# A change to a kernel

A Trainium2 kernel in Tile. Each change is traced through the code before it is run; then its result is given, and at the end why.

## The inputs

From the reference program:

~~~python
D_MODEL = 1024
BATCH = 1
SEQ = 512
DEPTH = 2
GRID_W = 64
CTX_LEN = 256
N_BRANCH = 4
BRANCH_W = 512
HY_CH = 512
HY_ORDER = 2
HY_BANDS = 16
HY_EMB = 1 + 2 * HY_BANDS
HY_FFN = 64
HY_MIN_DECAY = 3.07
HY_MAX_DECAY = 15.35
GA_HEADS = 4
GA_KV = 2
GA_HD = 128
ML_HEADS = 4
ML_HD = 128
ML_CHUNK = 64
ML_GATES = 2 * 2 * ML_HEADS
WA_HEADS = 8
WA_KV = 2
WA_HD = 64
WINDOW = 128
Q_BLOCK = 128
ROPE_BASE = 10000.0
D_FF = 4 * D_MODEL
EPS = 1e-6
NEG_INF = -1e30
HY_COLS = 3 * HY_CH
GA_COLS = (GA_HEADS + 2 * GA_KV) * GA_HD
ML_COLS = 4 * ML_HEADS * ML_HD + ML_GATES
WA_COLS = (WA_HEADS + 2 * WA_KV) * WA_HD
GATE_COLS = N_BRANCH * D_MODEL
N_IN = HY_COLS + GA_COLS + ML_COLS + WA_COLS + GATE_COLS
kernel_name = "hybrid_parallel_gated_diffusion_block"
_first_inputs = setup_inputs
_narrow_inputs = setup_inputs
~~~

The reference program's inputs, by name, type and shape:

~~~text
x: float32 [1, 512, 1024]
c: float32 [1, 1024]
ctx: float32 [1, 256, 1024]
c_ctx: float32 [1024]
w_mod: float32 [2, 1024, 6144]
b_mod: float32 [2, 6144]
ln1_g: float32 [2, 1024]
ln2_g: float32 [2, 1024]
w_in: float32 [2, 1024, 9488]
hy_conv_w: float32 [2, 3, 1536]
hy_conv_b: float32 [2, 1536]
hy_pe_w1: float32 [2, 33, 64]
hy_pe_b1: float32 [2, 64]
hy_freq: float32 [2, 2, 64]
hy_pe_w2: float32 [2, 64, 64]
hy_pe_b2: float32 [2, 64]
hy_pe_w3: float32 [2, 64, 2048]
hy_decay: float32 [2, 2048]
hy_skip: float32 [2, 2, 512]
ga_q_g: float32 [2, 128]
ga_k_g: float32 [2, 128]
ml_conv_w: float32 [2, 3, 1024]
ml_conv_b: float32 [2, 1024]
ml_gate_b: float32 [2, 16]
ml_norm_g: float32 [2, 512]
wa_sink: float32 [2, 8]
w_up: float32 [2, 4, 512, 1024]
w_out: float32 [2, 1024, 1024]
mlp_w1: float32 [2, 1024, 4096]
mlp_b1: float32 [2, 4096]
mlp_w2: float32 [2, 4096, 1024]
mlp_b2: float32 [2, 1024]
final_g: float32 [1024]
~~~

## The kernel

This version passes the check below. Parts that the changes do not touch are left out, as marked.

~~~python
import itertools
import math
from collections import deque
from contextlib import ExitStack
import numpy as np
import concourse.bass as bass
import concourse.tile as tile
from concourse import mybir
from concourse._compat import with_exitstack
F32 = mybir.dt.float32
F32R = mybir.dt.float32r
BF16 = mybir.dt.bfloat16
I32 = mybir.dt.int32
AF = mybir.ActivationFunctionType
ALU = mybir.AluOpType
AX = mybir.AxisListType
PSUM = bass.MemoryType.PSUM
DRAM = bass.MemoryType.DRAM
P = 128
D = 1024
KD = D // P
SEQ = 512
CTX = 256
TOT = SEQ + CTX
DEPTH = 2
EPS = 1e-6
NEG = -1e30
# ... lines 28 to 34 stand in the diff
     "mla": 3, "mlb": 3.5, "mlc": 1.7, "mld": 4.0, "mlh": 5.0, "ml1": 1.0, "ml2": 5.5, "ml3": 2.5, "hy1": 3.0, "hy2": 1.6, "hy3": 4.5, "hy4": 3.75, "hy5": 3.0,
     "sp1": 3.0, "sp2": 2.5, "sp3": 1.33, "sp4": 0.5, "eager": 1, "hold": 0.5, "lr": 7.0, "gr": 5.0, "lw": 7.0, "x0": 9.0, "x2": 18.0, "x3": 5.9, "ns": 2.3, "nm": 3.0, "n1": 2.5, "lm": 0, "ni": 1.5}
MAGIC = 12582912.0
class Unit:
    def __init__(self, lab, body, pre=None, kind=None, end=False, after=0.0):
        self.lab, self.body, self.pre, self.kind, self.end, self.after = lab, body, pre, kind, end, after
        self.loaded = False
VROWS = [
    ("b_mod", 48), ("ln1_g", 8), ("ln2_g", 8), ("hy_conv_w", 36), ("hy_conv_b", 12), ("hy_skip", 8),
    ("ml_conv_w", 24), ("ml_conv_b", 8), ("ml_norm_g", 4), ("mlp_b1", 32), ("mlp_b2", 8),
    ("ga_q_g", 1), ("ga_k_g", 1),
]
def host_constants():
    f8, f4 = np.float64, np.float32
    c = {"ident": np.eye(P, dtype=f4)}
    s = np.arange(P)[:, None]
    rel = np.arange(3 * P)[None, :] - P
    c["mask_m"] = np.where(np.abs(s - rel) <= P, 0.0, NEG).astype(f4)[:, np.r_[0:P, 2 * P : 3 * P]]
    pos = np.arange(SEQ)
    row, col = (pos // 64).astype(f4), (pos % 64).astype(f4)
    for nm, hd in (("ga", 128), ("wa", 64)):
        q = hd // 4
        inv = (np.float32(10000.0) ** (-np.arange(q, dtype=f4) / f4(q))).astype(f4)
        cos, sin = np.zeros((P, SEQ), f4), np.zeros((P, SEQ), f4)
# ... lines 59 to 64 left out
    for n in (SEQ, CTX):
        N = 2 * n
        b0 = np.arange(n // 2)
        if n == SEQ:
# ... lines 69 to 74 left out
        cuts = [(0, 4), (2, 4), (1, 2)] if n == SEQ else [(0, 2), (1, 2)]
# ... lines 76 to 89 left out
    return {k: np.ascontiguousarray(v) for k, v in c.items()}
@with_exitstack
def hybrid_block(ctx: ExitStack, tc: tile.TileContext, I, C, out, dbg=None, stop=None):
# ... lines 93 to 102 left out
    cnt, ph, clk, last, busy = [0], ["pre"], [0.0], [None], [False]
    def uid(s):
        cnt[0] += 1
        return f"{ph[0]}__{s}_{cnt[0]}"
    def slot(dt=F32, name="s"):
        return sp.tile([P, TOT], dt, tag="t", name=uid(name), bufs=NT)
    def big(dt=F32, name="s"):
        return sp.tile([P, 1024], dt, tag="s", name=uid(name), bufs=NS)
# ... lines 111 to 124 left out
    def acc_tile(segs, filler=False):
# ... lines 126 to 163 left out
    def in_order(ins, cost):
        after(ins, last[0])
        last[0] = ins
        clk[0] += cost
# ... lines 168 to 200 left out
    for l, n in ((0, SEQ), (0, CTX), (1, SEQ)):
# ... lines 202 to 208 left out
    def load_vectors(l):
        vt = cp.tile([P, 256], F32, tag=f"vec{l}", name=f"vec{l}")
        raw = []
        def loads(early, eng):
            if not raw:
                raw.extend([slot(name="vraw"), slot(name="vraw")])
                nc.gpsimd.memset(raw[1][:, :P], 0.0)
            for nm, k in VROWS:
# ... lines 217 to 225 left out
                while o < k:
# ... lines 227 to 249 left out
    def load(src):
        raw = rawtile().rearrange("p (k n) -> p k n", k=4)
        if callable(src):
# ... lines 253 to 260 left out
    def proj(pieces, halves, mov):
        last_ = len(halves) - 1
        for x, half in enumerate(halves):
# ... lines 264 to 266 left out
            for t0, n, ap in pieces:
                for a, c in [(t0, n)] if n <= 512 else [(t0, 512), (t0 + 512, n - 512)]:
                    ps, q = ap[:, a - t0 : a - t0 + c], slice(a, a + c)
                    for k in range(4):
                        bH, bL = mov(4 * x + k)
                        mm(ps, H[:, k, :], bH[:, q], x == 0 and k == 0, False)
                        mm(ps, H[:, k, :], bL[:, q], False, False)
                    for k in range(4):
                        mm(ps, L[:, k, :], mov(4 * x + k)[0][:, q], False, x == last_ and k == 3)
                    yield 0.0
    def now(g):
        for lat in g:
            clk[0] += lat or 0.0
# ... lines 280 to 322 left out
    def mod_block(l, vt, j):
# ... lines 324 to 346 left out
        lab = f"mod{l}"
        us = [Unit(lab, body(b, x), pre(b, x), "r", end=x == 1) for b in range(4) for x in range(2)]
        return us, Unit(lab, finish(), end=True)
# ... lines 350 to 358 left out
    def rms_cols(xs, a, t0, n):
# ... lines 360 to 362 left out
        for k in range(1, KD):
# ... lines 364 to 367 left out
            else:
                parts.append(s2)
# ... lines 370 to 382 left out
    def norm_piece(xs, a, piece, made, done, sc, sh, hH, hL):
        while piece not in made:
# ... lines 385 to 388 left out
    def norm_mod(xs, segs, pbf, sc, sh, hH, hL, ready=lambda x: True):
# ... lines 390 to 392 left out
        def turn(e, ins):
            after(ins, tail.get(e))
            tail[e] = ins
        A, V, G = nc.scalar, nc.vector, nc.gpsimd
        for x in range(2):
            while not ready(x):
                yield 0.3
            for t0, n in segs:
                q, v = slice(t0, t0 + n), 0 if t0 < SEQ else 1
# ... lines 402 to 407 left out
                def first(k):
                    if k % 4 == 3:
                        turn("P", G.tensor_tensor(T[k][:, q], xs[k][:, q], pc[:, q], ALU.mult))
                    else:
                        turn("V", V.scalar_tensor_tensor(T[k][:, q], xs[k][:, q], col(sc, k), pc[:, q] if x else pb, ALU.mult, ALU.mult))
# ... lines 413 to 423 left out
                first(4 * x + 3)
                first(4 * x)
                first(4 * x + 1)
                second(4 * x)
                first(4 * x + 2)
# ... lines 429 to 454 left out
    def filter_hidden(l, n, eng):
# ... lines 456 to 467 left out
        yield max(6.0, 17.0 - clk[0])
# ... lines 469 to 476 left out
    hidden, sines, begun = {}, {}, set()
    def spectrum_inputs(l, n):
        kt = n // P
        tabs = []
        for nm in ("fc", "fs"):
# ... lines 482 to 484 left out
            tabs.append(tv)
# ... lines 486 to 499 left out
    def filter_spectrum(l, n, inputs):
        kt, nb = n // P, n // 256
        h2, sd = hidden[l, n], spec[l, n]
        tabs, rs, parts, fetch, ahead = inputs
# ... lines 504 to 566 left out
                        tt(kk[:, m * 256 : m * 256 + 256], pe[:, 0:256], od[:, :256], op)
                        put(kk[:, m * 256 : m * 256 + 256], ri, m)
                    if ri:
                        yield WT["sp3"]
            tt(acc[:, 0:256], acc[:, 0:256], acc[:, 256:512], ALU.add)
            pc = pf1()
            for c in range(2):
                mm(pc[:, c : c + 1], acc[:, c * P : (c + 1) * P], ones, True, True)
            r0 = o * 4 + hf * 2
            rsqrt_cols(rs[:, r0 : r0 + 2], pc[:, 0:2], 2)
            yield WT["sp4"]
    def filters(l, ns):
        for n in ns:
            wait = filter_hidden(l, n, nc.scalar if l == 0 and n == SEQ else nc.sync)
            next(wait)
            yield 0.0
            if n == SEQ:
                yield from wait
                while l not in begun:
                    yield 0.5
            inputs = spectrum_inputs(l, n)
            yield 9.0
            yield from wait
# ... lines 590 to 595 stand in the diff
            return [load((lambda raw, x=x: permute(raw, x)) if permute else wcols(w, x)) for x in range(2)]
        while busy[0]:
            yield 0.4
        busy[0] = True
        ahead = weights(*specs[0])
        if paired:
            second = weights(*specs[1])
        yield LEAD
        for i, (col, segs, permute, use) in enumerate(specs):
            W = ahead
            if paired and i < 2:
                if i == 0:
                    Ws = W, second
                    ps2 = [acc_tile(t[1]) for t in specs[:2]]
                    yield from paired(ps2, Ws, mov)
                else:
                    ahead = weights(*specs[2])
                use(ps2[i])
                continue
            if i + 1 < len(specs):
                ahead = weights(*specs[i + 1])
            ps = acc_tile(segs)
            yield from proj(ps, W, mov)
            use(ps)
        busy[0] = False
    def by_halves(ps, W, mov):
        for x in range(2):
            for a in range(2):
                yield from proj(ps[a], [None] * x + [W[a][x]] + [None] * (1 - x), mov)
    def by_pieces(pieces, done):
        def f(ps, W, mov):
            for t0, n in pieces:
                while (t0, n) not in done:
                    yield 0.3
                for a in range(2):
                    yield from proj([(t0, n, cutout(ps[a], t0, n))], W[a], mov)
        return f
    def cutout(ps, t0, n):
        b0, _, ap = next(p for p in ps if p[0] <= t0 and t0 + n <= p[0] + p[1])
# ... lines 635 to 644 left out
    def window_branch(l, vt, mov, segs, ymk, late, paired):
# ... lines 646 to 684 left out
        full = [LAT, CTXS]
        nblk = 6 if CTXS in segs else 4
# ... lines 687 to 699 left out
        yield from intake(l, [(WA0 + 640, full, None, lambda ps: evac(vs, ps)), (WA0 + 512, full, None, use_k), query(0)], mov, paired)
# ... lines 701 to 712 left out
        def next_query(j):
            yield from intake(l, [query(j)], mov)
            yield WT["waq"]
            Q[j] = stack_q(rope2(*Q[j], segs), segs)
        def step(j, i, r):
# ... lines 718 to 720 left out
                    if i < 4:
                        k0, k1 = max(0, (i - 1) * P), min(SEQ, (i + 2) * P)
# ... lines 723 to 727 left out
                    for c0, c1, a, b in ([(w0, 512, k0, k1)] if nb else []) + [(512, TOT, SEQ, TOT)]:
# ... lines 729 to 746 left out
                    PT = slot(name="wpt")
                    if r == 0:
                        nc.scalar.copy(PT[:, :o], px[:, :o])
                    else:
                        nc.vector.tensor_copy(PT[:, :o], px[:, :o])
                    PTs[j, i, r] = PT
                    if r == 0:
                        return
                    yield WT["wa2"]
                    while (j, i, 0) not in PTs:
                        yield 0.3
                    if i == 0:
                        Y[j] = ymk(j)
                    py = p1()
                    pts = [PTs.pop((j, i, x)) for x in range(2)]
                    ktile = [k0 // P + b for b in range(nb // P)] + [4, 5]
                    for b, kt_ in enumerate(ktile):
                        for x in range(2):
                            mm(py[64 * x : 64 * x + 64, 0:P], V[:, kt_ * P + 64 * x : kt_ * P + 64 * x + 64],
                               pts[x][:, b * P : (b + 1) * P], b == 0, b == len(ktile) - 1, pos=(0, 64 * x))
                    Y[j]((i * P, P), py)
                    if i == nblk - 1:
                        Y[j]()
        for j in range(4):
# ... lines 771 to 776 stand in the diff
        full = [LAT, CTXS]
        cs = big(name="gcs")
        nc.sync.dma_start(cs[:, 0:512], C["ga_cos"])
        nc.sync.dma_start(cs[:, 512:1024], C["ga_sin"])
        def take(ps, nm, lat=True):
            s, sq, sw = slot(name="gr"), slot(name="gsq"), slot(name="gsw")
            evac(s, ps, lambda d, a: act(d, a, AF.Identity, scale=vcol(vt, nm)))
            if lat:
                for b in range(4):
                    o = (b ^ 1) * 32
                    nc.sync.dma_start(sw[b * 32 : b * 32 + 32, 0:512], s[o : o + 32, 0:512])
            evac(sq, ps, lambda d, a: act(d, a, AF.Square))
            return s, sq, sw
        def prep(s, sq, sw, sg, normed):
            q = span(sg)
            nt0, nt1 = q.start // P, q.stop // P
            pc = p1()
            for j in range(nt0, nt1):
                mm(pc[:, j : j + 1], sq[:, j * P : (j + 1) * P], ones, True, True)
            r = tiny(8, "gr")
            rsqrt_cols(r[:, nt0:nt1], pc[:, nt0:nt1], nt1 - nt0, scale=1.0 / P)
            yield WT["gap"]
            if LAT in sg:
                tt(sw[:, 0:512], sw[:, 0:512], cs[:, 512:1024], ALU.mult, eng=nc.gpsimd)
# ... lines 801 to 813 left out
        nblk = 6 if CTXS in segs else 4
# ... lines 815 to 827 left out
        def rows(kv, h):
            yield from intake(l, (key(kv) if kv is not None else []) + [query(h)], mov)
# ... lines 830 to 855 left out
            nc.vector.reciprocal(st[:, 3:4], st[:, 2:3])
            ts(pr[:, lo:TOT], pr[:, lo:TOT], st[:, 3:4], None, ALU.mult)
            yield WT["ga1"]
            px = p2()
            for b in range(lo // P, 6):
                tr(px[:, b * P : (b + 1) * P], pr[:, b * P : (b + 1) * P])
            PT = big(name="gpt")
            if i % 2 == 0:
                nc.scalar.copy(PT[:, lo:TOT], px[:, lo:TOT])
            else:
                nc.vector.tensor_copy(PT[:, lo:TOT], px[:, lo:TOT])
            yield WT["ga2"]
            py = p1()
            if i == 0:
                Y[h] = ymk(h)
            for b in range(lo // P, 6):
                mm(py[:, 0:P], V[:, b * P : (b + 1) * P], PT[:, b * P : (b + 1) * P], b == lo // P, b == 5)
            Y[h]((i * P, P), py)
            if i == nblk - 1:
                Y[h]()
        yield from rows(0, 0)
        yield WT["gas"]
        for h in range(4):
# ... lines 879 to 884 stand in the diff
        full = [LAT, CTXS]
        with_c = CTXS in segs
        hs = P ** -0.5
        raw = rawtile()
        nc.sync.dma_start(raw[:, :128].rearrange("p (k n) -> p k n", k=KD),
                          I["w_in"][l][:, ML0 + 2048 : ML0 + 2064].rearrange("(k p) n -> p k n", p=P))
        W = []
        for x in range(2):
            H, L = (t.rearrange("p k n -> p (k n)") for t in whalf())
            nc.gpsimd.memset(H.bitcast(F32), 0.0)
            nc.gpsimd.memset(L.bitcast(F32), 0.0)
# ... lines 896 to 901 stand in the diff
        nc.vector.memset(gb, 0.0)
        for g in range(4):
            nc.sync.dma_start(gb[32 * g : 32 * g + 4, 0:1],
                              I["ml_gate_b"][l, 4 * g : 4 * g + 4].rearrange("(p o) -> p o", o=1))
        G = slot(name="mG")
        evac(G, pg, lambda d, a: ts(d, a, gb[:, 0:1], None, ALU.add))
        def silu_conv(ps, ci, sg):
            u, o = slot(name="mu"), slot(name="mq")
            conv3(u, ps, vcol(vt, "ml_conv_w", ci), vcol(vt, "ml_conv_w", 8 + ci),
                  vcol(vt, "ml_conv_w", 16 + ci), vcol(vt, "ml_conv_b", ci))
            q = span(sg)
            th = slot(name="mth")
            act(th[:, q], u[:, q], AF.Tanh, scale=0.5)
            stt(o[:, q], th[:, q], 1.0, u[:, q], ALU.add, ALU.mult)
            return o
        gh = tiny(8, "gh")
        b0 = vbase["ml_norm_g"]
        ts(gh[:, 0:4], vt[:, b0 : b0 + 4], 0.5, None, ALU.mult)
        S = {}
        def head(h):
            T = {}
            def use(nm, f):
                def g(ps):
                    T[nm] = f(ps)
                return g
            def take_v(ps):
                v = slot(name="vT")
                evac(v, ps)
                return v
            yield from intake(l, [
                (ML0 + 1024 + h * P, full, None, use("v", take_v)),
                (ML0 + 512 + h * P, full, None, use("k", lambda ps: silu_conv(ps, 4 + h, full))),
                (ML0 + h * P, segs, None, use("q", lambda ps: silu_conv(ps, h, segs)))], mov)
            q, k = T["q"], T["k"]
            pt = tokens_major(T["v"], full)
            V = big(name="mV")
            Vv = V[:, : 6 * 129].rearrange("p (j c) -> p j c", c=129)
            nc.vector.tensor_copy(Vv[:, :, 0:128], pt[:, :TOT].rearrange("p (j c) -> p j c", c=P))
            nc.vector.memset(Vv[:, :, 128:129], 1.0)
            S[h] = q, k, Vv
# ... lines 942 to 1001 left out
        def mix(h):
# ... lines 1003 to 1098 left out
                            mm(pc[:, i * 129 : i * 129 + 129], Wc[:, j * 256 + i * P : j * 256 + (i + 1) * P],
                               Vv[:, 4 + j, :], x == 0, x == len(js) - 1)
                    finish_h(pc[:, 0:258].rearrange("p (a b c) -> p a b c", a=1, c=129),
                             colE[:, 4:6, cidx : cidx + 1], 512, 2)
            nt = w.stop // P
            sq = slot(name="msq")
            tt(sq[:, w], hsum[:, w], hsum[:, w], ALU.mult, eng=nc.gpsimd)
            ss = tiny(8, "mss")
            nc.vector.tensor_reduce(ss[:, :nt], sq[:, w].rearrange("p (j c) -> p j c", c=P), AX.X, ALU.add)
            r = tiny(8, "mr")
            rsqrt_cols(r[:, :nt], ss[:, :nt], nt, scale=1.0 / P)
            tt(hsum[:, w].rearrange("p (j c) -> p j c", c=P), hsum[:, w].rearrange("p (j c) -> p j c", c=P),
               r[:, :nt].unsqueeze(2).to_broadcast([P, nt, P]), ALU.mult)
            so = slot(name="so")
            yield from intake(l, [(ML0 + 1536 + h * P, segs, None,
                                   lambda ps: evac(so, ps, lambda d, a: act(d, a, AF.Tanh, scale=0.5)))], mov)
            po = p2()
            for i in range(nt):
                tr(po[:, i * P : (i + 1) * P], hsum[:, i * P : (i + 1) * P])
            y = slot(name="my")
            stt(y[:, w], so[:, w], 1.0, po[:, w], ALU.add, ALU.mult)
            ts(y[:, w], y[:, w], gh[:, h : h + 1], None, ALU.mult)
            ymk(h)(None, y, nc.gpsimd)
# ... lines 1122 to 1131 stand in the diff
            tv = []
            for j, nm in enumerate(("ap", "am", "tp", "tm")):
                k = kt if j < 2 else nb
                c = n if j < 2 else n // 2
                if n == SEQ:
                    b_ = big(name="dft") if j >= 2 else fw[j]
                    v = b_.rearrange("p (k n) -> p k n", k=k)
                else:
                    v = t[:, j * 256 : (j + 1) * 256].rearrange("p (k n) -> p k n", k=k)
# ... lines 1141 to 1146 stand in the diff
            U[ct] = [slot(name="hu") for _ in range(3)]
            def spec_(g):
                ci = g * 4 + ct
                return (HY0 + ci * P, segs, None,
                        lambda ps: conv3(U[ct][g], ps, vcol(vt, "hy_conv_w", ci), vcol(vt, "hy_conv_w", 12 + ci),
                                         vcol(vt, "hy_conv_w", 24 + ci), vcol(vt, "hy_conv_b", ci)))
            yield from intake(l, [spec_(g) for g in range(3)], mov)
        def conv(ct, o, t0, n):
            u = U[ct]
            y = u[0]
            kt, nb, half = n // 256, n // P, n // 2
            tv = tabs[n]
            kk = big(name="spec")
            kv_ = kk[:, : nb * 256].rearrange("p (b r c) -> p b r c", b=nb, r=2)
            nc.sync.dma_start(kk[:, : nb * 256].rearrange("p (b c) -> p b c", c=P),
                              spec[l, n][o, ct].rearrange("b r p c -> p (b r) c"))
            if ct == 3 and o and t0 == segs[-1][0]:
                near_end()
            pm = slot(name="pm")
            a, b_ = y[:, t0 : t0 + half], y[:, t0 + half : t0 + n][:, ::-1]
            tt(pm[:, 0:half], a, b_, ALU.add)
            tt(pm[:, half:n], a, b_, ALU.subtract)
            yield WT["hy1"]
# ... lines 1170 to 1201 left out
            act(ms[:, :half], pi[:, half:n], AF.Copy, scale=rs)
            stt(yf[:, 0:half], pi[:, 0:half], rs, ms[:, :half], ALU.mult, ALU.add)
            stt(yf[:, half:n][:, ::-1], pi[:, 0:half], rs, ms[:, :half], ALU.mult, ALU.subtract)
            q = slice(t0, t0 + n)
            stt(yf[:, :n], y[:, q], vcol(vt, "hy_skip", o * 4 + ct), yf[:, :n], ALU.mult, ALU.add)
            tt(y[:, q], yf[:, :n], u[1 + o][:, q], ALU.mult, eng=None if ct == 3 and o else nc.gpsimd)
        def mix(ct):
            for o in range(2):
                yield from pipe([conv(ct, o, t0, n) for t0, n in segs])
                if ct < 3 or o == 0:
                    yield WT["hy4"]
            ymk(ct)(None, U[ct][0], nc.gpsimd if ct < 3 else None)
        done = set()
        def lane(cts):
            for ct in cts:
                while len(U.get(ct, ())) < 4:
                    yield 0.3
                yield from mix(ct)
                done.add(ct)
        def feed():
            for ct in range(1, 4):
                while ct == 3 and 0 not in done:
                    yield 0.3
# ... lines 1225 to 1231 stand in the diff
                yield from pipe([mix(ct)] + ([inputs(ct + 1)] if ct < 3 else []))
        else:
            U[0].append(None)
            yield from pipe([lane((0, 2)), lane((1, 3)), feed()], 3)
    kept = {}
    def ymaker(l, n, segs):
        yd = dram([4, 2, P, TOT], f"yd{l}_{n}")
        w = span(segs)
        def mk(j):
            H, L = slot(F32R, "yH"), slot(F32R, "yL")
            def put(seg=None, src=None, leng=None):
                if src is not None:
                    q = w if seg is None else slice(seg[0], seg[0] + seg[1])
                    src = src[:, w] if seg is None else src[:, : seg[1]]
                    low(H[:, q], L[:, q], src, leng=leng)
                if seg is None and n == 0 and j == 3:
                    kept[l] = [H, L]
                    dump(f"ya{l}", H[:, w].bitcast(F32), lambda d: d[j][:, w])
                elif seg is None:
                    for x, t in enumerate((H, L)):
                        nc.sync.dma_start(yd[j, x][:, w], t[:, w].bitcast(F32))
                    dump(f"y{'abcd'[n]}{l}", H[:, w].bitcast(F32), lambda d: d[j][:, w])
            return put
        return yd, mk
    def gate_units(l, n, m, mov, segs, put, after=0.0):
# ... lines 1257 to 1262 left out
        def body(x):
            if x == 0:
                T["ps"] = acc_tile(segs, True)
            yield from proj(T["ps"], [None] * x + [W.pop(x)] + [None] * (1 - x), mov)
# ... lines 1267 to 1269 left out
    def pipe(gens, depth=2):
        it, live, more = iter(gens), [], True
        while True:
            while more and len(live) < depth:
                g = next(it, None)
                if g is None:
                    more = False
                else:
                    live.append([g, clk[0]])
            if not live:
                return
            e = next((e for e in live if e[1] <= clk[0] + 1e-6), None)
            if e is None:
                yield min(e[1] for e in live) - clk[0]
                continue
            try:
                e[1] = next(e[0]) + clk[0]
            except StopIteration:
                live.remove(e)
            yield 0.0
    jobs, side, mods = deque(), deque(), deque()
    cur = [None, 0.0, None]
    def prefetch():
        for q, kind in ((jobs, "w"), (mods, "r")):
            n = 1 if cur[0] is not None and cur[0].kind == kind else 0
            for u in itertools.islice(q, 6):
                if u.pre is None:
                    continue
                if n >= 2 or not u.loaded and u.after > clk[0] + 1e-6:
                    break
                if not u.loaded:
                    ph[0] = u.lab
                    u.pre()
                    u.loaded, u.after = True, clk[0] + WT["lw" if kind == "w" else "lr"]
                n += 1
    def queues():
        if cur[2] is not None:
            return [cur[2]] if cur[2] else []
        return [q for q in (side, mods, jobs) if q]
    def next_fill():
        if cur[0] is not None:
            return cur[1]
        return min([q[0].after for q in queues()] + [1e9])
# ... lines 1313 to 1315 left out
                return False
            if u.end:
                return True
            t += WT["gr"] if u.kind == "w" else 0.1
        return True
    def fill_step():
        mine, t = ph[0], clk[0] + 1e-6
        if cur[0] is None:
            prefetch()
            ph[0] = mine
            q = next((q for q in queues() if ready(q, t)), None)
            if q is None or q is jobs and cur[2] is None and side and side[0].after <= t + WT["hold"]:
                return False
            cur[0], cur[1] = q.popleft(), 0.0
            cur[2] = None if cur[0].end else q
            prefetch()
        if cur[1] > t:
            ph[0] = mine
            return False
        ph[0] = cur[0].lab
        try:
            cur[1] = next(cur[0].body) + clk[0]
        except StopIteration:
# ... lines 1339 to 1344 stand in the diff
            if ready <= clk[0] + 1e-6:
                if WT["eager"] and cur[0] is None and cur[2] is None and side and side[0].after <= clk[0]:
                    fill_step()
                ph[0] = lab
                try:
                    ready = next(gen) + clk[0]
# ... lines 1351 to 1357 stand in the diff
    def drain():
        while cur[0] is not None or jobs or side or mods:
            if not fill_step():
                clk[0] = max(next_fill(), clk[0] + 0.05)
    def side_steps(lab, g):
        def one(u):
            lat = next(g, None)
            if lat is not None:
                side.appendleft(Unit(lab, None, end=True, after=clk[0] + lat))
                side[0].body = one(side[0])
            return
            yield
        u = Unit(lab, None, end=True)
        u.body = one(u)
        side.append(u)
    def up_weights(l, n, m):
        src = I["w_up"][l, n][:, m * P : (m + 1) * P]
        def perm(raw):
            for r in range(2):
                nc.sync.dma_start(raw[64 * r : 64 * r + 64],
                                  src[256 * r : 256 * r + 256, :].rearrange("(k p) n -> p k n", p=64))
        return load(perm if n == 3 else src)
    def y_load(yd, w, tile_, nt=4):
        ys = []
        for j in range(nt):
            t = [tile_() for _ in range(2)]
            for x in range(2):
                nc.sync.dma_start(t[x][:, w].bitcast(F32), yd[j, x][:, w])
            ys.append(t)
        return ys
    def merge_units(l, n, mov, segs, yd, gd=None, first=False):
        w = span(segs)
        T = {}
        after = clk[0] + 6.0
        def tanh_to(m):
            def put(ps):
                T["g", m] = gslot()
                evac(T["g", m], ps, lambda d, a: act(d, a, AF.Tanh, scale=0.5))
            return put
        def pre(m):
            def f():
                if m == 0:
                    T["y"] = y_load(yd, w, yslot)
                T["w", m] = up_weights(l, n, m)
                if gd is not None:
                    sg = gslot()
                    nc.sync.dma_start(sg[:, w], gd[m][:, w])
                    T["g", m] = sg
                if not first:
                    T["a", m] = gslot()
                    nc.sync.dma_start(T["a", m][:, w], accd[m][:, w])
            return f
        def body(m):
            pu = acc_tile(segs, True)
            yield from proj(pu, [T.pop(("w", m))], lambda k: T["y"][k])
            sg = T.pop(("g", m))
            for t0, c, ap in pu:
                stt(sg[:, t0 : t0 + c], sg[:, t0 : t0 + c], 1.0, ap, ALU.add, ALU.mult)
            if not first:
                ac = T.pop(("a", m))
                tt(ac[:, w], sg[:, w], ac[:, w], ALU.add, eng=nc.gpsimd)
                sg = ac
            nc.sync.dma_start(accd[m][:, w], sg[:, w])
        us = []
        for m in range(KD):
            if gd is None:
                us += gate_units(l, n, m, mov, segs, tanh_to(m), after)
            us.append(Unit(f"mg{n}x{l}", body(m), pre(m), "w", end=True, after=after))
        return us
    def last_merge(l, n, gd, segs, yd, out_):
        w = span(segs)
        ys = y_load(yd, w, lambda: slot(F32R, "y0"), 3)
        first = 3 if len(segs) > 1 else 4
        Ws = [up_weights(l, n, m) for m in range(first)]
        yield 0.0
        ys.append(kept[l])
        def part(ps, W, ks):
            for t0, c, ap in ps:
                for a, b in [(t0, c)] if c <= 512 else [(t0, 512), (t0 + 512, c - 512)]:
                    for k in ks:
                        mm3(ap[:, a - t0 : a - t0 + b], (W[0][:, k, :], W[1][:, k, :]),
                            tuple(y[:, a : a + b] for y in ys[k]), k == 0, k == 3)
                    yield 0.0
        head = []
        for m in range(KD):
            sg, ac = gslot(), slot(name="ac")
            nc.sync.dma_start(sg[:, w], gd[m][:, w])
            nc.sync.dma_start(ac[:, w], accd[m][:, w])
            if m == 0:
                for i in range(first):
                    head.append(acc_tile(segs, i > 1))
                    yield from part(head[i], Ws[i], range(3))
            if m < first:
                pu = head[m]
                yield from part(pu, Ws[m], range(3, 4))
            else:
                pu = acc_tile(segs)
                yield from part(pu, up_weights(l, n, m), range(4))
            for t0, c, ap in pu:
                stt(sg[:, t0 : t0 + c], sg[:, t0 : t0 + c], 1.0, ap, ALU.add, ALU.mult)
            tt(ac[:, w], sg[:, w], ac[:, w], ALU.add, eng=nc.gpsimd if m < WT["lm"] else None)
            H, L = yslot(), big(F32R, "mL")
            low(H[:, w], L[:, w], ac[:, w])
            out_.append((H, L))
    def residual(x, ps, g, k):
        for t0, n, ap in ps:
            for a, b, v in ((0, SEQ, 0), (SEQ, TOT, 1)):
# ... lines 1465 to 1467 left out
    def out_proj(l, mov, segs, xs, pieces, made):
        w = span(segs)
        last2 = []
        for k in range(KD):
# ... lines 1472 to 1475 left out
            xs.append(x)
            if k == KD - 2:
                prefetch()
                ph[0] = f"out{l}"
            if k < KD - 2:
                yield from proj(ps, W, lambda i: mov[i])
                residual(x, ps, modT[l][:, 16:24, :], k)
            else:
                last2.append((k, W, ps))
        for t0, n in pieces:
            for k, W, ps in last2:
                part = [(t0, n, cutout(ps, t0, n))]
                yield from proj(part, W, lambda i: mov[i])
                residual(xs[k], part, modT[l][:, 16:24, :], k)
            made.add((t0, n))
    def mlp(l, vt, xs, mov, segs, near_end, first2, pieces, made, tail):
# ... lines 1492 to 1498 left out
        def up(c):
            a, early = [], []
            for j in range(4):
                f = c * 4 + j
                if c == 0 and j < 2:
                    if j == 0:
                        early = [(acc_tile(segs), weights1(i)) for i in range(2)]
                        yield from first2([e[0] for e in early], [e[1] for e in early], mov)
                    ps = early[j][0]
                else:
                    ps = acc_tile(segs)
                    W = weights1(f)
                    yield from proj(ps, W, mov)
# ... lines 1512 to 1516 left out
                a.append((H, L))
# ... lines 1518 to 1531 left out
        def down_last(a):
            last2 = []
            for m in range(KD):
# ... lines 1535 to 1540 left out
                else:
                    last2.append((m, W, ps))
# ... lines 1543 to 1554 left out
        tail.append(down_last(prev))
    full = [LAT, CTXS]
# ... lines 1557 to 1560 left out
    side_steps("spec0", filters(0, (SEQ, CTX)))
    fill_step()
    for j in range(6):
# ... lines 1564 to 1566 left out
        toks.append(t)
    vts[0], vloads0, vturn = load_vectors(0)
# ... lines 1569 to 1572 left out
    def load_block(i):
        for x in range(2):
            j = EARLY_BLOCKS[i]
            src = I["w_mod"][0][512 * x : 512 * x + 512, j * 512 : (j + 1) * 512].rearrange("(k p) n -> p k n", p=P)
            if i < 2:
                dst = stage[i][:, 4 * x : 4 * x + 4, :]
                nc.sync.dma_start(dst, src)
                early.extend(dst[:, k, :] for k in range(4))
            else:
                for y in range(2):
                    dst = big(name="stage").rearrange("p (u n) -> p u n", n=512)
                    nc.sync.dma_start(dst, src[:, 2 * y : 2 * y + 2, :])
                    early.extend(dst[:, k, :] for k in range(2))
# ... lines 1586 to 1589 left out
    def stat_x():
        ss, r = const("ss", [P, 12]), tiny(8, "r")
        for pr in range(3):
            yield max(0.0, WT["x0"] + 3.0 * pr - clk[0])
# ... lines 1594 to 1611 left out
        pbs.append(pb)
    def early_mod():
        turn_c()
        yield max(0.0, WT["x2"] - clk[0])
        vturn(True)
        for i, j in enumerate(EARLY_BLOCKS):
            yield max(0.0, WT["x2"] + 1.0 + WT["x3"] * i - clk[0])
# ... lines 1619 to 1630 left out
    sc1, scaled = cp.tile([P, KD, 2], F32, tag="msc01", name="msc0_1"), set()
    def first_norm():
        while 0 not in scaled or not pbs:
            yield 0.3
        hH, hL = (hp.tile([P, KD, TOT], F32R, tag=t, name=uid(t)) for t in ("hH", "hL"))
        first.extend((hH, hL))
        yield from norm_mod(xs, full, lambda t0, n: pbs[0][:, t0 : t0 + n], sc1, modT[0][:, 0:8, :], hH, hL, lambda x: x in scaled)
    first = []
# ... lines 1639 to 1641 left out
    def mod_units(l, js):
        blocks = [mod_block(l, vts[l], j) for j in js]
        us = list(blocks[0][0])
        for a, b in zip(blocks, blocks[1:] + [None]):
            if b is not None:
                us += b[0]
            us.append(a[1])
        return us
    def norms(pieces, made, sc, sh, hH, hL):
        hdone.clear()
        a = slot(name="ssq")
        return [norm_piece(xs, a, p, made, hdone, sc, sh, hH, hL) for p in pieces]
    def then(done, pieces, f):
        while not all(p in done for p in pieces):
            yield 0.5
        f()
    hdone = set()
    run("mod0", pipe([stat_x(), early_mod(), first_norm()], 3))
    for l in range(DEPTH):
        segs = full if l < DEPTH - 1 else [LAT]
# ... lines 1662 to 1664 left out
        if l == 0:
            hH, hL = first
# ... lines 1667 to 1670 left out
            before = tail + norms(full, made, sc1, modT[l][:, 0:8, :], hH, hL)
        if l + 1 < DEPTH:
            vts[l + 1], vloads, vturn1 = load_vectors(l + 1)
        mov = hview(hH, hL)
        for k in range(KD):
            if f"h{l}" in dbg:
                dump(f"h{l}", hH[:, k, :].bitcast(F32), lambda d, k=k: d[k])
        def late():
            spill(xs, w)
            if l == 0:
                vloads0(False, nc.sync)
        gd = {n: dram([KD, P, TOT], f"gate{l}_{n}") for n in (2, 0)}
        def store_to(n, m):
            def put(ps):
                sg = gslot()
                evac(sg, ps, lambda d, a: act(d, a, AF.Tanh, scale=0.5))
                nc.sync.dma_start(gd[n][m][:, w], sg[:, w])
            return put
        if l == 0:
            mods.extend(mod_units(l, range(4, 12)))
        def first_jobs():
            for n in (2, 0):
                for m in range(KD):
# ... lines 1694 to 1726 stand in the diff
        ts(modT[l][:, 16:24, :], modT[l][:, 16:24, :], 0.5, None, ALU.mult)
        ph[0] = f"out{l}"
        if l + 1 < DEPTH:
            mods.extend(mod_units(l + 1, range(4)))
        hH = hp.tile([P, KD, TOT], F32R, tag="hH", name=uid("hH"))
        hL = hp.tile([P, KD, TOT], F32R, tag="hL", name=uid("hL"))
        pieces = segs if len(segs) > 1 else [(0, 256), (256, 256)]
        xs, made, tail, xmade = [], set(), [], set()
        before = [out_proj(l, res, segs, xs, pieces, xmade)] + norms(pieces, xmade, sc2, modT[l][:, 24:32, :], hH, hL)
        def next_layer(late, l=l):
            mine = ph[0]
            if l + 1 < DEPTH and not late:
                side_steps(f"spec{l + 1}", filters(l + 1, (SEQ,)))
            elif l + 1 < DEPTH:
                mods.extend(mod_units(l + 1, range(4, 12)))
                prefetch()
            ph[0] = mine
        body = mlp(l, vt, xs, hview(hH, hL), segs, next_layer, by_pieces(pieces, hdone), pieces, made, tail)
        run(f"mlp{l}", pipe(before + [body], 9), pace=PACE["mlp"])
        drain()
    ph[0] = "fin"
    fg = slot(name="fg")
    nc.sync.dma_start(fg[0:8, :P], I["final_g"].rearrange("(k p) -> k p", p=P))
# ... lines 1750 to 1754 left out
    def finish(t0, n):
        while (t0, n) not in made:
# ... lines 1757 to 1759 left out
        lat = next(stat)
        for k in range(KD):
            act(xs[k][:, q], xs[k][:, q], AF.Copy, scale=fgc[:, k : k + 1])
        yield lat
        r = yield from stat
        pss = []
        for j in range(t0 // P, (t0 + n) // P):
            pss.append(p2())
# ... lines 1768 to 1775 left out
    run("fin", pipe(tail + [finish(*p) for p in pieces], 9))
# ... lines 1777 to 1780 left out
def kernel(**inputs):
# ... lines 1782 to 1785 left out
    def add(dst, name, key, a):
        a = np.ascontiguousarray(a)
        arrays[key] = a
        dst[name] = nc.dram_tensor(key, a.shape, mybir.dt.from_np(a.dtype), kind="ExternalInput").ap()
    for name in _INS:
        add(ins, name, f"in_{name}_dram", inputs[name])
    for name, a in host_constants().items():
        add(consts, name, f"const_{name}_dram", a)
    out = nc.dram_tensor("out_0_dram", (1, SEQ, D), F32, kind="ExternalOutput").ap()
# ... lines 1795 to 1798 left out
~~~

## The check

Each version is built for the chip and then run in the instruction-level simulator with its race detector on. The run must end, and the outputs must be finite and agree with the reference within bounds. A version can fail by a data race, a semaphore race, a deadlock, NaN or inf, wrong values, a read of memory that it has not written, or a refusal by the build. The simulator fills memory that was never written with NaN and refuses most reads of bytes that still belong to an earlier tile. Tile gives a tile its slot at its first write; tiles of one tag take their slots in the order in which the code first writes them, while other ready work may be reordered; a deadlock over slots is found when the kernel is built. The race detector takes semaphore waits and drains, with what follows from them, as order. Queue order serves between TensorE's matmuls and transposes, except in the row-tile case below; on another engine it does not order a compute instruction's write after an earlier compute instruction's read, whatever the distance. It also counts as data races, when nothing orders them, two engines on one PSUM bank and 32-partition quadrant, reads included; two matmuls from different row tiles of one tiling mode into one bank and quadrant; and two Pool instructions in which different Q7 cores both read or both write the same 16 partitions, the cores being counted from each operand's start partition. A wait on an engine's compute instruction covers its earlier compute instructions. Most reads of SBUF or PSUM bytes last written under another tensor's name are refused, padding included.

## Change 1, to the kernel above

~~~diff
--- before.py
+++ after.py
@@ -28,7 +28,7 @@
 HY0, GA0, ML0, WA0, GT0 = 0, 1536, 2560, 4624, 5392
 LAT = (0, SEQ)
 CTXS = (SEQ, CTX)
-NT, NS = 17, 8
+NT, NS, NEAR = 17, 8, 3
 LEAD = 7.0
 PACE = {"hy0": 6, "hy1": 2.55, "mlp": 7}
 WT = {"wa1": 4.0, "wa2": 1.4, "waq": 6.0, "wak": 3.0, "gap": 3.19, "gaq": 2.0, "ga1": 4.0, "ga2": 1.4, "gas": 6.0,
@@ -590,6 +590,9 @@
             yield from filter_spectrum(l, n, inputs)
     def hview(hH, hL):
         return lambda k: (hH[:, k, :], hL[:, k, :])
+    def hint(n):
+        near.add(n)
+        yield 0.0
     def intake(l, specs, mov, paired=None):
         def weights(col, segs, permute, use):
             w = I["w_in"][l][:, col : col + P]
@@ -771,6 +774,8 @@
             items = [step(j, i, r) for i in range(nblk) for r in range(2)]
             if j < 3:
                 items.insert(3, next_query(j + 1))
+            else:
+                items.insert(NEAR, hint("ga"))
             yield from pipe(items)
     def global_branch(l, vt, mov, segs, ymk):
         w = span(segs)
@@ -879,6 +884,8 @@
             items = [step(h, i) for i in range(nblk)]
             if h < 3:
                 items.insert(2, rows(1 if h == 1 else None, h + 1))
+            else:
+                items.insert(2, hint("ml"))
             yield from pipe(items)
     def mlstm_branch(l, vt, mov, segs, ymk):
         w = span(segs)
@@ -896,6 +903,7 @@
             quad = lambda t: t.rearrange("p (k g c) -> p k g c", k=4, g=4)
             low(quad(H)[:, :, :, 0:4], quad(L)[:, :, :, 0:4], quad(raw[:, x * 64 : x * 64 + 64]), heng=nc.vector)
             W.append([t.rearrange("p (k n) -> p k n", k=4) for t in (H, L)])
+        yield LEAD
         pg = acc_tile(full)
         yield from proj(pg, W, mov)
         gb = tiny(8, "gb")
@@ -1122,10 +1130,10 @@
         yield from pipe([columns(), head(0)])
         yield WT["mlh"]
         for h in range(4):
-            yield from pipe([mix(h)] + ([head(h + 1)] if h < 3 else []))
+            yield from pipe([mix(h)] + ([head(h + 1)] if h < 3 else [hint("hy")]))
     def hyena_branch(l, vt, mov, segs, ymk, near_end):
         tabs = {}
-        for n in (SEQ, CTX) if CTXS in segs else (SEQ,):
+        def tables(n):
             kt, nb = n // 256, n // P
             fw = [big(name="dft") for _ in range(2)] if n == SEQ else None
             t = big(name="dft") if n == CTX else None
@@ -1141,6 +1149,11 @@
                 nc.sync.dma_start(v, C[f"{nm}{n}"].rearrange("(k p) n -> p k n", p=P))
                 tv.append(v)
             tabs[n] = tv
+        def late_tables():
+            while "ml" not in ended:
+                yield 0.3
+            for n in (SEQ, CTX) if CTXS in segs else (SEQ,):
+                tables(n)
         w = span(segs)
         U = {}
         def inputs(ct):
@@ -1225,7 +1238,7 @@
                 yield from inputs(ct)
                 yield WT["hy5"]
                 U[ct].append(None)
-        yield from inputs(0)
+        yield from pipe([inputs(0), late_tables()])
         yield WT["hy5"]
         if len(segs) > 1:
             for ct in range(4):
@@ -1339,6 +1352,19 @@
             cur[0] = None
         ph[0] = mine
         return True
+    def staged(lab, n, strand):
+        while n not in near:
+            yield 0.3
+        while True:
+            ph[0] = lab
+            try:
+                lat = next(strand)
+            except StopIteration:
+                break
+            if begun_[-1:] != [lab]:
+                begun_.append(lab)
+            yield lat
+    near, ended, begun_ = set(), set(), [""]
     def run(lab, gen, pace=0):
         ready, i = clk[0], 0
         while True:
@@ -1351,7 +1377,8 @@
                 except StopIteration:
                     return
                 i += 1
-                if pace and i % pace == 0:
+                every = pace() if callable(pace) else pace
+                if every and i % every == 0:
                     fill_step()
             elif not fill_step():
                 clk[0] = min(ready, max(next_fill(), clk[0] + 0.05))
@@ -1694,33 +1721,40 @@
                     jobs.extend(gate_units(l, n, m, mov, segs, store_to(n, m)))
         if l == 0:
             first_jobs()
-        yds = {}
-        for n, lab, branch in ((3, "wa", window_branch), (1, "ga", global_branch), (2, "ml", mlstm_branch),
-                               (0, "hy", hyena_branch)):
-            yds[n], mk = ymaker(l, n, segs)
-            res, extra = [], []
+        near.clear()
+        ended.clear()
+        near.add("wa")
+        merges, strands = [], []
+        def mixer(n, lab, branch):
+            yd, mk = ymaker(l, n, segs)
+            extra = []
             if n == 3:
                 extra = [late, by_pieces(full, hdone) if l else by_halves]
             elif n == 0:
-                merge = last_merge(l, 0, gd[0], segs, yds[0], res)
-                extra = [lambda: next(merge)]
+                merges.append(last_merge(l, 0, gd[0], segs, yd, res))
+                extra = [lambda: next(merges[0])]
             strand = branch(l, vt, mov, segs, mk, *extra)
             if l and n == 3:
                 strand = pipe(before + [then(hdone, full, first_jobs), strand], 9)
-            run(f"{lab}{l}", strand, pace=PACE.get(f"{lab}{l}", 0))
-            if n == 3 and l == 0:
-                vturn(False)
+            yield from staged(f"{lab}{l}", lab, strand)
+            if n == 3:
+                if l == 0:
+                    vturn(False)
+                while side:
+                    yield 0.2
             if n == 2 and l == 0:
                 vloads(True, nc.sync)
                 vloads(False, nc.sync)
             if n == 0 and l == 0:
                 vturn1(True)
                 vturn1(False)
-            while n == 3 and side:
-                if not fill_step():
-                    clk[0] = max(next_fill(), clk[0] + 0.05)
             if n:
-                jobs.extend(merge_units(l, n, mov, segs, yds[n], gd.get(n), first=n == 3))
+                jobs.extend(merge_units(l, n, mov, segs, yd, gd.get(n), first=n == 3))
+            ended.add(lab)
+        res = []
+        run("", pipe([mixer(*a) for a in ((3, "wa", window_branch), (1, "ga", global_branch), (2, "ml", mlstm_branch),
+                                          (0, "hy", hyena_branch))], 4), pace=lambda: PACE.get(begun_[-1], 0))
+        merge = merges[0]
         drain()
         sc2 = mod_scale(l, vt, 4, "ln2_g")
         run(f"mg0x{l}", merge)
~~~

### Trace

1. The diff, hunk by hunk.
 - `NEAR = 3` is added; `NT, NS = 17, 8` stay, so tags "t" and "s" keep 17 and 8 slots.
 - `hint(n)` adds a name to `near` and yields 0.0.
 - Window j = 3: `items.insert(NEAR, hint("ga"))`. Global h = 3: `items.insert(2, hint("ml"))`.
 - mLSTM: `yield LEAD` (7.0) between its gate weights and `pg = acc_tile(full)`; `hint("hy")` beside `mix(3)`.
 - Hyena: table loads become `tables(n)`, called by `late_tables` once "ml" is in `ended`, beside `inputs(0)`.
 - `staged`, `near`, `ended`, `begun_`; `run` takes a callable pace.
 - The loop over four branches becomes four `mixer` generators in one `pipe(..., 4)`. `merges` and `res` are shared by closure.

2. Names. `hint` and `staged` read `near` from the enclosing function, bound before any `run` call. `mixer` reads `res`, and `res = []` stands before `run("", ...)`. `merges[0]` is appended on the first step of the hyena mixer, which `pipe` with depth 4 starts along with the rest; `near_end` calls it far later. `PACE.get(begun_[-1], 0)` starts at "" and gives 0. These close.

3. Can the generators stall for ever? "wa" is in `near` from `near.add("wa")`. "ga" comes from the 4th item of window's last pipe, "ml" from the 3rd item of global's last, "hy" from `mix(3)`'s pipe. `late_tables` waits for `ended.add("ml")`, which needs `mix(3)` to end; that includes an `intake`, which waits on `busy[0]`. Hyena's `inputs(0)` may hold `busy[0]`, but its three specs end with `busy[0] = False`. There is no cycle. `while side: yield 0.2` returns to `run`, which calls `fill_step` or advances `clk`. It closes.

4. Weights. Can two intakes hold halves at once? Window at j = 3 has no `next_query`, and global at h = 3 has no `rows`, so the successor's intake meets none from its predecessor. `mix(3)` and `inputs(0)` are serialized by `busy`. The mLSTM gate weights (two halves) now live across `yield LEAD` without the lock. Only fill units can load meanwhile, because global has no intake left. An ordinary intake likewise holds `ahead` across `yield LEAD` while fills run, so the number held is alike. It closes.

5. Are the gate weights written before use? `nc.gpsimd.memset(H.bitcast(F32), 0.0)` and `low(...)` still precede `proj(pg, W, mov)`, now with a yield between. Tile tracks the accesses, so the pause changes no order of data.

6. Tag "s" at hyena's start. For SEQ the tables take `fw` (2) and two more; for CTX one: 5 of 8. Taken while `mix(3)` still held `mV` and its own tiles they would press on the pool. `while "ml" not in ended: yield 0.3` puts their first writes after the last read that `mix(3)` emits. `conv` reads `tabs[n]`, and `pipe([inputs(0), late_tables()])` ends before any mix starts. It closes.

7. Tag "t", mLSTM into hyena: `inputs(0)` writes three "hu" tiles. In earlier trips `mix(h)` ran beside `head(h + 1)`, which writes `vT` and two sets of `mu`, `mq`, `mth`. The new companion asks for less. Afterwards `vloads(True, ...)` adds two `vraw` tiles, as they stood beside hyena before. It closes.

8. Tag "t", window into global, is the tight place. At layer 0, window's j = 3 has 12 steps; the hint is item 3. Live then: K, V and Q tiles, two Y tiles, two steps' score tiles, one to three `wpt`, and perhaps the late `vraw` pair until `vturn(False)`. Global's `rows(0, 0)` can add `gr`, `gsq`, `gsw` for key and for query plus a V. Taken all at once this may pass 17. A PT written after the 17th would wait on tiles that need that PT, and the build would find the cycle.
 Do they coincide? The intake first yields `LEAD` = 7.0. Each full-width projection has 24 matmuls over 768 columns, about 18,400 cycles, 7.7 µs at the warm 2.4 GHz clock that the Trainium skill's TensorE page gives. So three projections put evacuations near 15, 23 and 31 µs after the start, longer with window steps between. Window is first in the outer `pipe`, and its inner 0.0 yields keep it chosen, so its nine remaining items go ahead of the intake pieces. Most of its tiles are released by the time the last global tiles are first written. The allocation lines of K, Q and scores are left out, so the count stays open but leans to fitting.

9. Tag "s", side filters. Before, `while n == 3 and side` emptied `side` before global began; now only window's mixer waits. At layer 0 a CTX or SEQ spectrum may overlap `gcs` and the `gpt` tiles. Those spectrum tiles already overlapped window, and `fill_step` prefers `side` over `jobs`, so it probably ends during window's tail. How many big tiles it holds is left out; this remains a second slot risk. In layer 1, `drain()` after mlp0 leaves `side` empty, but `down_last`, which runs in window's strand, fills it again through `next_layer`.

10. Merge order. Window's `merge_units(..., first=True)` must enter `jobs` before those of global, which read `accd`. They are appended when window ends and `side` is empty; global needs four heads after that point. `jobs` is one deque, and units from mLSTM come later still. For `accd` to be read unwritten, `side` would have to outlast the whole of global. This closes in practice.

11. DRAM spill and last merge. `y_load(yd, w, ..., 3)` runs in `near_end` at ct = 3, o = 1, last segment. For layer 0 the mixes of ct 0 to 2 ended in earlier pipes; for layer 1 the lanes keep ct 2 fed ahead of ct 3. `kept[l]` is written by `ymk(3)` before `run(f"mg0x{l}", merge)` goes on.

12. PSUM. Interleaved branches take their own tiles, and Tile gives two live tiles separate banks. The printed steps read `px` and `pc` in the trip that fills them. Global's `py` goes to `Y[h]` at once. So the printed holds do not grow across yields, and no new engine pair on one bank is left unordered.

13. Weighing. Names, locks, tables and merge order close on printed lines. The first fault that could be met is a build-time slot deadlock at window into global or with the side spectrum; it is possible, not certain. The riskiest new access is global's first `gr`/`gsq`/`gsw` writes beside window's j = 3, held apart by `yield LEAD` and by window's place first in `pipe`. The forecast is a pass, with deadlock as the main alternative.

Verdict before the run: it passes the check (chance of passing: 57 in 100).

### Result

The version read memory that it had not written, or went out of bounds.

~~~text
RuntimeError: Attempt to read data for sbuf tensor vec0_139 (id: 35) accessed memory that's uninitialized
~~~

## Trying a fix

The message reports a read of `vec0_139`, layer 0's vector table `vt`, where nothing was written; it names neither column nor reader. The printed order gives a cause. `late` loads the second group of rows, and `vturn(False)` evidently turns them into `vt`. Change 1 lets global begin at `hint("ga")`, but `mixer` still calls `vturn(False)` only after `staged` ends for window. Global's `take` reads `vcol(vt, nm)` for its query and key gains, likely `ga_q_g` and `ga_k_g` of that group, while window's last steps run. A repair has to emit the turn after `late`'s loads and before global's first evacuation. Holding global until window ends would undo the overlap, so global's mixer makes the turn at its start. mLSTM and hyena start later and are covered; layer 1's table is turned before layer 1 begins.

~~~diff
--- before.py
+++ after.py
@@ -1707,4 +1707,5 @@
             if l == 0:
                 vloads0(False, nc.sync)
+                near.add("vec")
         gd = {n: dram([KD, P, TOT], f"gate{l}_{n}") for n in (2, 0)}
         def store_to(n, m):
@@ -1737,8 +1738,11 @@
             if l and n == 3:
                 strand = pipe(before + [then(hdone, full, first_jobs), strand], 9)
+            if n == 1 and l == 0:
+                while "ga" not in near or "vec" not in near:
+                    yield 0.3
+                ph[0] = f"{lab}{l}"
+                vturn(False)
             yield from staged(f"{lab}{l}", lab, strand)
             if n == 3:
-                if l == 0:
-                    vturn(False)
                 while side:
                     yield 0.2
~~~

The turn now precedes every instruction of layer 0's global branch, and `near.add("vec")` keeps it behind the loads even if `late` is called late in window. The two `vraw` tiles are likely released sooner, which eases tag "t". The turn takes PSUM in the middle of window, but as one call without a yield. The build already fitted its slots before this patch; the moved turn may shift them, and a later fault in the new overlap may have been hidden. A pass is likely. Chance of passing: 82 in 100.

The patched version passed the check.

The pass bears out the missing turn of `vt` as the fault, and the patch cures it. It does not show which column was refused or which instruction read it; the body of `vturn` and the call of `late` are left out, so what the turn writes is inferred from the message and the run. Global now also waits for "vec"; how long depends on where window calls `late`. The change otherwise stays. The patched version was not run on a chip.

## Why change 1 failed

The rule behind the message: the simulator refuses most reads of bytes never written, and a write that is emitted later in the trace does not count for them.

In the passing kernel the loop ran `run(f"{lab}{l}", strand, ...)` for window to its end and then called `vturn(False)`, before it built the strand of global. That sequence of plain calls was the protection, and no wait or flag stood for it.

A chip would compute with wrong values. Tile derives dependencies from the traced accesses, so a read traced before its write gets no wait for it, and the values read would be stale SBUF bytes. Not run on a chip.

The trace in hindsight. Step 1 described the loop becoming mixers without listing the move of `vturn(False)`, and no step asked who reads what it writes. Step 8 came closest: it named the "late `vraw` pair until `vturn(False)`", counted them as slots, and stopped. It even placed global's projections and evacuations alongside window's steps. Step 8's claim that window's nine remaining items go ahead of the intake pieces is false as a rule: a window step yields `WT["wa2"]`, and when its live steps all wait, the outer `pipe` turns to global. Nothing printed makes window finish before global's first evacuation. Step 13 repeats the claim with "held apart", and it is wrong to name the `gr`/`gsq`/`gsw` writes as the riskiest new access and a slot deadlock as the first fault to be met: the fault was a read of `vt`. Its forecast of a pass was false as well.

Step 2 checked that names were bound in Python and called that closed, without checking tile contents. Step 10's "global needs four heads after that point" is false, since global may start before window ends. The deadlocks of steps 8 and 9 did not occur: the failing version got as far as the read, and the patched version, which still lets global start before window ends, built and ran.

To carry over. When stages that ran one after another are made to overlap, list each call that stood between them, such as one that fills a shared vector tile, and check that it is still traced before the next stage's first read of what it writes.
